# A change to a kernel

A Trainium2 kernel in Tile for eight cores. Each change is traced through the code before it is run; then its result is given, and at the end why.

## The inputs

From the reference program:

~~~python
D_MODEL = 1024
BATCH = 1
SEQ = 1024
DEPTH = 1
PLE_DIM = 256
D_FF = 2816
HG_HEADS = 8
HG_DK = 128
HG_DV = 128
HG_WIDTH = HG_HEADS * HG_DK
HG_VWIDTH = HG_HEADS * HG_DV
CHUNK = 64
POOL_WINDOWS = (2, 4, 8, 16)
POOL_GROUPS = 4
POOL_CH = 128
POOL_WIDTH = POOL_GROUPS * POOL_CH
IN_SIZES = (HG_WIDTH, HG_WIDTH, HG_VWIDTH, HG_VWIDTH, POOL_WIDTH, D_MODEL, D_MODEL)
IN_COLS = HG_WIDTH * 2 + HG_VWIDTH * 2 + POOL_WIDTH + 2 * D_MODEL
EPS = 1e-6
kernel_name = "hybrid_hgrn2_pool_macaron_block"
_drawn_inputs = setup_float32
def setup_float32(seed: int = 0) -> dict:
    key = jax.random.key(0)
    ks = jax.random.split(key, 26)
    L = DEPTH
    return {
        "x": jax.random.normal(ks[0], (BATCH, SEQ, D_MODEL), jnp.float32),
        "p": jax.random.normal(ks[1], (DEPTH, BATCH, SEQ, PLE_DIM), jnp.float32),
        "ffn1_norm": _gain(ks[2], (L, D_MODEL)),
        "ffn1_w1": _normal(ks[3], (L, D_MODEL, D_FF), D_MODEL),
        "ffn1_w3": _normal(ks[4], (L, D_MODEL, D_FF), D_MODEL),
        "ffn1_w2": _normal(ks[5], (L, D_FF, D_MODEL), D_FF),
        "mix_norm": _gain(ks[6], (L, D_MODEL)),
        "w_in": _normal(ks[7], (L, D_MODEL, IN_COLS), D_MODEL),
        "hgrn_lb": 0.1 * jax.random.normal(ks[8], (L + 1, HG_WIDTH), jnp.float32),
        "hgrn_onorm": _gain(ks[9], (L, HG_VWIDTH)),
        "w_branch_a": _normal(ks[10], (L, HG_VWIDTH, D_MODEL), HG_VWIDTH),
        "pool_w": _normal(ks[11], (L, POOL_GROUPS, POOL_CH, POOL_CH), POOL_CH),
        "pool_scale": _gain(ks[12], (L, POOL_WIDTH)),
        "w_branch_b": _normal(ks[13], (L, POOL_WIDTH, D_MODEL), POOL_WIDTH),
        "w_out": _normal(ks[14], (L, D_MODEL, D_MODEL), D_MODEL),
        "ffn2_norm": _gain(ks[15], (L, D_MODEL)),
        "ffn2_w1": _normal(ks[16], (L, D_MODEL, D_FF), D_MODEL),
        "ffn2_w3": _normal(ks[17], (L, D_MODEL, D_FF), D_MODEL),
        "ffn2_w2": _normal(ks[18], (L, D_FF, D_MODEL), D_FF),
        "ple_norm": _gain(ks[19], (L, D_MODEL)),
        "ple_w_gate": _normal(ks[20], (L, D_MODEL, D_MODEL), D_MODEL),
        "ple_w_proj": _normal(ks[21], (L, PLE_DIM, D_MODEL), PLE_DIM),
        "ple_post_norm": _gain(ks[22], (L, D_MODEL)),
        "final_norm": _gain(ks[23], (D_MODEL,)),
    }
def setup_float32(seed=0):
    import zlib
    import numpy as np
    out = dict(_drawn_inputs(seed))
    spreads = {}
    factors = {'ffn1_norm': 6.679,
     'mix_norm': 4.826,
     'hgrn_lb': 8.0,
     'hgrn_onorm': 99.517,
     'pool_scale': 79.926,
     'ffn2_norm': 27.494,
     'ple_norm': 200.0,
     'ple_post_norm': 200.0,
     'final_norm': 24.628}
    for name, (base, spread) in spreads.items():
        noise = np.random.default_rng([zlib.crc32(name.encode()), seed]).standard_normal(out[name].shape)
        drawn = base * np.exp(spread * noise) if base else spread * noise
        out[name] = __import__('jax').numpy.asarray(drawn.astype(out[name].dtype))
    for name, factor in factors.items():
        out[name] = (out[name] * factor).astype(out[name].dtype)
    return out
def setup_inputs():
    return {k: jnp.asarray(v).astype(jnp.bfloat16) for k, v in setup_float32(0).items()}
~~~

## The kernel

This version passes the check below. Parts that the changes do not touch are left out, as marked.

~~~python
import numpy as np
import ml_dtypes
import concourse.bass as bass
from concourse import mybir
from concourse.libnrt import PhysicalAddress
from concourse.replica_groups import get_dma_mask_from_physical, logical_to_physical_core_id
from concourse.kernels.custom_comms.operand import DstId, remote_transfer
BF = mybir.dt.bfloat16
F32 = mybir.dt.float32
ACT = mybir.ActivationFunctionType
OP = mybir.AluOpType
P = 128
EPS = 1e-6
GROUP = [list(range(8))]
NFF = 11
WINDOWS = (2, 4, 8, 16)
def input_shard_spec():
    ab = ("core_a", "core_b")
    return {
        "x": (None, ab, None),
        "p": (None, None, ("core_a", "core_b", "hbm"), None),
        "ffn1_w1": (None, None, "hbm"),
# ... lines 23 to 35 left out
NM = 8
def _shared_consts():
    s = np.arange(P)[:, None]
    t = np.arange(P)[None, :]
    parts = [np.eye(P), s <= t]
    for b in (64, 32, 16):
        ref = (t // (2 * b)) * 2 * b + b - 1
        parts.append(np.where(t > ref, (s > ref) & (s <= t), (s > t) & (s <= ref)))
    ref = (t // 16) * 16 + 7
    parts.append(1.0 * ((s > ref) & (s <= t)) - 1.0 * ((s > t) & (s <= ref)))
    parts.append(s > t)
    parts.append((s // 16 == t // 16) & (s <= t))
    return np.concatenate([np.asarray(a, np.float32) for a in parts], axis=1).astype(ml_dtypes.bfloat16)
NRANK = 6 * P + 3
# ... lines 50 to 66 left out
def kernel(tc, ins, outs):
    nc = tc.nc
    pe, act, dve, pool_e, sp = nc.tensor, nc.scalar, nc.vector, nc.gpsimd, nc.sync
    out = outs[0]
    cst_d = nc.inline_tensor(_shared_consts(), name="cst_tab")
    rk_d = nc.inline_tensor(_rank_consts(), name="rank_tab")
    ENG = mybir.EngineType
# ... lines 74 to 79 left out
    ):
        def K(name, shape, dt=BF, tag=None):
            return kp.tile(shape, dt, name=name, tag=tag or name)
        def lg(name, shape, dt=F32):
            return pb.tile(list(shape), dt, name=name, tag="lg")
        def sm(name, shape, dt=F32):
            return ps.tile(list(shape), dt, name=name, tag="sm")
        DEPTH = 3
        CLAMP = float(np.exp(80.0))
        def mm(o, l, r, start, stop):
            pe.matmul(o, lhsT=l, rhs=r, start=start, stop=stop)
# ... lines 91 to 93 left out
        xn = K("xn0", [P, 2, 1024], tag="xn")
        pool_e.dma_start(out=vec[:], in_=ins["ffn1_norm"][0].rearrange("(k c) -> k c", c=P))
        for c in range(2):
            for h in range(2):
# ... lines 98 to 105 left out
        SW = 4 * P + 4 + 32
# ... lines 107 to 110 left out
        def ld(out, in_):
            after, gate_on[0] = gate_on[0], None
            d = sp.dma_start(out=out, in_=in_)
            dep = lambda x: tc.add_manual_dep(d.ins, x.ins.name, mybir.DependencyInfo(
                mybir.DependencyClass.Sync, mybir.DependencyReason.DATA))
            if len(inflight) >= 6:
                dep(inflight[-(DEPTH if len(inflight) > 9 else 6)])
            if after is not None:
                dep(after)
            inflight.append(d)
        def bcast_row(dst, src):
            ld(dst, src.partition_broadcast(P).rearrange("q o c -> q (o c)"))
        lbr = K("lbr", [P, 2, 512], tag="qs")
        def small_loads():
            sp.dma_start(out=vec2[0:8, :], in_=ins["mix_norm"][0].rearrange("(k c) -> k c", c=P))
            sp.dma_start(out=vec2[8:16, :], in_=ins["ffn2_norm"][0].rearrange("(k c) -> k c", c=P))
            sp.dma_start(out=vec2[16:18, :], in_=ins["pool_scale"][0].rearrange("(k c) -> k c", c=P))
# ... lines 128 to 141 left out
        def load_down(n):
            a2 = ins["ffn%d_w2" % n][0]
            w2 = []
            for c in range(6):
                nk = 2 if c < 5 else 1
                t = K("w2_%d_%d" % (n, c), [P, nk, 1024], tag="w2_%d" % c)
                ld(t[:], a2[c * 256:c * 256 + nk * P, :].rearrange("(k p) c -> p k c", p=P))
                w2.append(t)
            return w2
# ... lines 151 to 159 left out
        def load_win(n, tags):
            w = 256 if n == "u" else 512
            cw = w // len(tags)
            ts = []
            for i, tag in enumerate(tags):
                t = K("win_%s%d" % (n, i), [P, 8, cw], tag=tag)
                step = 4 if cw == 512 else 8
                for kk in range(0, 8, step):
                    ld(t[:, kk:kk + step, :], wi[kk * P:(kk + step) * P, bass.ds(hb * w + (off[n] + i * cw), cw)].rearrange("(k p) c -> p k c", p=P))
                ts.append(t)
            return ts
        pool_e.memset(cst[:, 0, :], 0.0)
        pool_e.affine_select(out=cst[:, 0, :], in_=cst[:, 0, :], pattern=[[-1, P]], compare_op=OP.not_equal,
                             fill=1.0, base=0, channel_multiplier=1)
        onB = K("onB", [P, 512])
        win = {"f": load_win("f", ["win_f"])}
        ident = cst[:, 0, :]
        CP, CLEV, CD, CS, MSK = 1, slice(1, 5), 5, 6, 7
# ... lines 178 to 188 left out
        S = K("S", [P, 8, P])
# ... lines 190 to 194 left out
        dve.memset(S[:, 4:8], 0.0)
        onec, mhalf = st[:, 13:14], st[:, 14:15]
        act.activation(st[:, 12:13], onec, ACT.Copy)
        def vbc(r0, n, w):
            return vecT[:, r0:r0 + n].unsqueeze(2).to_broadcast([P, n, w])
        def hs_(h):
            return slice(h * P, (h + 1) * P)
# ... lines 202 to 206 left out
        with cc_cm as cc:
            sem_i = [0]
            def next_sem():
                sem_i[0] += 1
                return cc.sems[sem_i[0] - 1]
            def swap(*pairs):
                sems = [next_sem() for _ in pairs]
                for arm in tc.SwitchCoreId([ENG.Pool], n=128):
                    pa = PhysicalAddress.from_phys(arm.pa.phys ^ 1)
                    for sem, (dst, src) in zip(sems, pairs):
                        cc.remote_dma_fused([remote_transfer(
                            dst_ids=[DstId(rid=pa.rid, pnc=pa.pnc)], dma_engine_mask=0xFFFF,
                            remote_sem=sem.sem, src=src, dst=dst)])
                for sem, (dst, src) in zip(sems, pairs):
                    cc.wait_inc(sem, 16, acquire=[dst])
            def gather(dsts, srcs):
                sems = [[next_sem() for _ in range(2)] for _ in srcs]
                for arm in tc.SwitchCoreId([ENG.Pool], n=256):
                    rank, parity = arm.logical % 8, arm.pa.node_id % 2
                    base = arm.logical % 128 - rank
                    phys = [logical_to_physical_core_id(base + r, parity) for r in range(8)]
                    assert phys[rank] % 128 == arm.pa.phys % 128
                    masks = [get_dma_mask_from_physical(phys[r] % 128, phys[0] % 128) for r in range(8)]
                    for (near, far), dst, src in zip(sems, dsts, srcs):
                        if rank:
                            pa = PhysicalAddress.from_phys(phys[0])
                            cc.remote_dma_fused([remote_transfer(
                                dst_ids=[DstId(rid=pa.rid, pnc=pa.pnc)], dma_engine_mask=masks[rank],
                                remote_sem=(near if rank < 4 else far).sem, src=src, dst=dst[:, rank - 1, :])])
                        else:
                            cc.wait_inc(near, sum(m.bit_count() for m in masks[1:4]), acquire=[dst[:, 0:3, :]])
                            cc.wait_inc(far, sum(m.bit_count() for m in masks[4:]), acquire=[dst[:, 3:7, :]])
            def rpow(dst, mean):
                dve.tensor_scalar(dst, mean, EPS, None, OP.add)
                n = dst.shape[-1]
                pool_e.tensor_tensor(dst, dst, mhalf if n == 1 else mhalf.to_broadcast([P, n]), OP.pow)
            dgs = {}
            def r_diag(i, h):
                dg = wk.tile([P, 2, P], BF, name="dg", tag="dg")
                dve.tensor_scalar(dg[:, 0], ident, rcol[:, i, h:h + 1], None, OP.mult)
                dve.scalar_tensor_tensor(dg[:, 1], ident, rcol[:, i, h:h + 1], dg[:, 0], OP.mult, OP.subtract)
                dgs[h] = dg
            def r_bcast(h, rs):
                for n in range(2):
                    mm(rs[:, hs_(h)], onesf[:], dgs[h][:, n], n == 0, n == 1)
            def r_store(rs):
                act.activation(rbc[:, 0, :], rs[:, 0:256], ACT.Copy)
                act.activation(rbc[:, 1, :], rs[:, 0:256], ACT.Copy, scale=0.5)
# ... lines 255 to 258 left out
            def sq_x(h, c):
                sq = wk.tile([P, 512], BF, name="sqx", tag="sq3")
                act.activation(sq[:], xn[:, h, c * 512:(c + 1) * 512], ACT.Square, scale=1.0 / 32,
                               accum_out=st[:, h * 2 + c:h * 2 + c + 1])
# ... lines 263 to 287 left out
            def up_mm(w1, w3, m, pp, hs, which=(0, 1), ks=range(8), first=True, last=7):
                c = min(m // 2, 4)
                o = (m - 2 * c) * P
                for i in which:
                    w = (w1, w3)[i]
                    for k in ks:
                        mm(pp[:, i, hs], w[c][:, k, o:o + P], hT[:, k, hs], first and k == 0, k == last)
            pend = []
            def up_flush():
                while pend:
                    m, ab, sl, gT = pend.pop(0)
                    dve.tensor_tensor(gT[:, m, :], ab[:, 1, :], sl[:], OP.mult)
            def up_evac(m, pp, gT):
                ab = wk.tile([P, 2, 256], F32, name="ab", tag="ab")
                dve.tensor_tensor(ab[:], pp[:], rbc[:], OP.mult)
                sl = wk.tile([P, 256], F32, name="sl", tag="sl")
                act.activation(sl[:], ab[:, 0, :], ACT.Silu)
                up_flush()
                pend.append((m, ab, sl, gT))
            def new_pp():
                return sm("up", [P, 2, 256])
            ALL = slice(0, 256)
# ... lines 310 to 337 left out
            def send(acc, h, ch, snd, scale):
                cs = slice(ch * 4, ch * 4 + 4)
                sent[0] = act.activation(snd[:, h, cs, :], acc[:], ACT.Copy, scale=scale)
                if ch == 1:
                    swap(*[(r_x1[h * 2 + c][:], snd[:, h, c * 4:c * 4 + 4, :]) for c in range(2)])
            def keep(acc, h, ch, resid, xres, scale):
                cs = slice(ch * 4, ch * 4 + 4)
                if scale == 1.0:
                    dve.tensor_tensor(xres[:, h, cs, :], acc[:], resid[:, h, cs, :], OP.add)
                else:
                    dve.scalar_tensor_tensor(xres[:, h, cs, :], acc[:], scale, resid[:, h, cs, :], OP.mult, OP.add)
            sqs = {}
            sent = [None]
            def take(h, ch, xres, g0, add=True, n_act=0, square=True):
# ... lines 352 to 359 left out
                sq = wk.tile([P, 4, P], BF, name="nsq", tag="nsq")
# ... lines 361 to 363 left out
            def ss_mm(h, rs):
                for ch in range(2):
                    for d in range(4):
                        mm(rs[:, 256 + h:257 + h], sqs[h, ch][:, d, :], oneb[:], ch == 0 and d == 0, ch == 1 and d == 3)
            snd = K("snd1", [P, 2, 8, P], tag="xn")
            def down(h):
                def part(acc, ch, ms):
                    for d in range(4):
                        ds = slice((ch * 4 + d) * P, (ch * 4 + d + 1) * P)
                        for m in ms:
                            mm(acc[:, d, :], w2[m // 2][:, m % 2, ds], gT[:, m, hs_(h)], m == 0 and d == 0, m == NFF - 1 and d == 3)
# ... lines 375 to 410 left out
            def nat(w, h, n):
                t = sm("nat", [P, n])
                for k in range(8):
                    mm(t[:], hT[:, k, hs_(h)], w[:, k, :], k == 0, k == 7)
                return t
            rs = lg("rs", (P, 512))
            def r_col(i, h, rs):
                rpow(rcol[:, i, h:h + 1], rs[:, 256 + h:257 + h])
# ... lines 419 to 469 left out
            ES = K("ES", [P, 2, 512])
            kn = K("kn", [P, 2, 512])
            ke = K("ke", [P, 2, 512])
            E = K("E", [P, 8, 4, P], tag="win_f")
            Ep = K("Ep", [P, 2, 8, P], tag="w2_0")
            tot = K("tot", [P, 8], F32)
            UA = K("UA", [P, 4, P], F32, tag="UA")
            stt = K("stt", [P, SW])
            def sums():
                act.activation(kn[:], lf[:], ACT.Exp)
                dve.tensor_scalar(kn[:], kn[:], -1.0, 1.0, OP.mult, OP.add)
                for h in range(2):
                    sp_ = sm("sfx", [P, 512])
                    mm(sp_[:], cst[:, CS, :], lf[:, h], True, True)
                    act.activation(ES[:, h], sp_[:], ACT.Exp)
                    dve.tensor_tensor(ke[:, h], kn[:, h], ES[:, h], OP.mult)
                totp = sm("totp", [P, 8])
                for n in range(8):
                    mm(totp[:, n:n + 1], lf[:, n // 4, (n % 4) * P:(n % 4 + 1) * P], cst[:, CP, P - 1:P], True, True)
                act.activation(tot[:], totp[:], ACT.Exp)
# ... lines 490 to 493 left out
            def r05(n):
                return rbc[:, 1:2, :].to_broadcast([P, n, 256])
# ... lines 496 to 500 left out
            def dmat(h, e):
                dp = sm("dp", [P, 4, P])
                mm(dp[:], lf[:, h, e * P:(e + 1) * P], cst[:, CLEV, :], True, True)
                act.activation(E[:, h * 4 + e], dp[:], ACT.Exp)
            def ddiag(h):
                dp = sm("dp", [P, 4, P])
                for e in range(4):
                    mm(dp[:, e, :], lf[:, h, e * P:(e + 1) * P], cst[:, CD, :], True, True)
                for i, sgn in enumerate((1.0, -1.0)):
                    act.activation(Ep[:, i, h * 4:h * 4 + 4, :], dp[:], ACT.Exp, scale=sgn)
# ... lines 511 to 562 left out
            def og_mm(h, cols=range(2)):
                if h not in ogps:
                    ogps[h] = sm("ogp", [P, 512])
                for c in cols:
                    for k in range(8):
                        mm(ogps[h][:, c * 256:(c + 1) * 256], hT[:, k, hs_(h)], win["og"][c][:, k, :], k == 0, k == 7)
            def og_act(h):
                act.activation(tog[:, h], ogps[h][:], ACT.Tanh, scale=rh[:, h:h + 1])
                act.activation(sog[:, h], ogps[h][:], ACT.Copy, scale=rh[:, h:h + 1])
            def og_pool(h):
                pool_e.tensor_tensor(sog[:, h], sog[:, h], onB[:], OP.mult)
            def og_dve(h):
                dve.scalar_tensor_tensor(sog[:, h], tog[:, h], 1.0, sog[:, h], OP.add, OP.mult)
            hb_pool, hb_dve = [e_.partition_id() % 2 for e_ in (pool_e, dve)]
            pst_p, pst_d, pst_t = [
                r_st[:].rearrange("p (j h) c -> p h j c", h=2)[:, bass.ds(b_, 1)].rearrange("p o j c -> p (o j) c")
# ... lines 579 to 587 left out
            def state_coefs():
                pool_e.tensor_tensor(tmp[:], pst_p[:, 0:3, 512:516], actB[:, 0], OP.mult)
                pool_e.tensor_tensor(tmp[:], tmp[:], actB[:, 1], OP.add)
                pool_e.tensor_tensor(cf[:, 1, :], actB[:, 0, 1, :], tmp[:, 2, :], OP.mult)
                pool_e.tensor_tensor(cf[:, 0, :], actB[:, 0, 0, :], tmp[:, 2, :], OP.mult)
                pool_e.tensor_tensor(cf[:, 0, :], cf[:, 0, :], tmp[:, 1, :], OP.mult)
                pool_e.tensor_tensor(*bcl(1, pst_p))
            dmat(1, 1)
            og_mm(0, range(1))
# ... lines 597 to 604 left out
            KQ = [KQ01[:, 0], KQ01[:, 1], K("KQ2", [P, 8, P], tag="w2_5")[:]]
# ... lines 606 to 624 left out
            def gate_mul(t):
                for c in range(2):
                    dve.tensor_tensor(xga[:, c].rearrange("p (a b) -> p a b", a=2), t[c][:], r05(2), OP.mult)
            def gate_tanh(dst):
                for c in range(2):
                    act.activation(dst[:, c * 2:c * 2 + 2, :].rearrange("p a b -> p (a b)"), xga[:, c], ACT.Tanh)
# ... lines 631 to 665 left out
            for h in range(2):
                o_ps = lg("o_ps", (P, 4, P))
                ops.append(o_ps)
                for e in range(4):
# ... lines 670 to 672 left out
                    mm(o_ps[:, e, :], qt[:, h * 4 + e, :], (S0b if h == 0 else Sm)[:, e, :], False, True)
            pool_e.tensor_tensor(hl[:], pst_p[:, 0:3, 516:548], prev[:].unsqueeze(2).to_broadcast([P, 3, 32]), OP.mult)
            for jj in (1, 2):
                pool_e.tensor_tensor(hl[:, 0], hl[:, 0], hl[:, jj], OP.add)
            pool_e.tensor_tensor(pl[:, :, 0:16], pl[:, :, 0:16], hl[:, 0].rearrange("p (g t) -> p g t", g=2), OP.add)
            og_pool(1)
            for h in range(2):
                og_dve(h)
            def head_norm(h):
                for e in range(4):
                    sq = wk.tile([P, P], BF, name="osq", tag="osq")
                    act.activation(sq[:], ops[h][:, e, :], ACT.Square, scale=128.0 ** -0.5, accum_out=so[:, h, e:e + 1])
                rpow(so[:, h], so[:, h])
            otps = {}
            def head_out(h):
                for e in range(4):
                    dve.scalar_tensor_tensor(og[:, h, e, :], ops[h][:, e, :], so[:, h, e:e + 1], sog[:, h, e * P:(e + 1) * P], OP.mult, OP.mult)
            def head_send(h):
                otp = sm("otp", [P, 4, P], BF)
                for e in range(4):
                    pe.transpose(otp[:, e, :], og[:, h, e, :], ident)
                dve.tensor_copy(osnd[:, h], otp[:])
                swap((r_o[:, h], osnd[:, h]))
            def mix():
                mp = sm("mix", [P, 2, 256])
                for g in range(2):
                    mm(mp[:, g, :], pw[:, g, :], pl[:, g, :], True, True)
                for g in range(2):
                    sent[0] = act.activation(osm[:, g, :], mp[:, g, :], ACT.Copy, scale=vecT[:, 24 + g:25 + g])
                swap((r_m[:], osm[:]))
# ... lines 703 to 726 left out
            gate_mul(gbp)
            gate_tanh(sgb)
            t2 = K("t2", [P, 4, 256], F32, tag="w2_3")
            yb = [sm("yb", [P, 2, 256]) for _ in range(2)]
            for c in range(4):
                cs = hs_(c)
                for k in range(4):
                    mm(yb[c // 2][:, c % 2, :], wb[:, k, cs], osm[:, k, :] if k < 2 else r_m[:, k - 2, :], k == 0, k == 3)
            for c in range(4):
                dve.scalar_tensor_tensor(t2[:, c, :], sgb[:, c, :], 1.0, yb[c // 2][:, c % 2, :], OP.add, OP.mult)
            ya = [lg("ya", (P, 4, P)) for _ in range(2)]
            def ya_mm(h, src, k0, cs=range(4)):
                for c in cs:
                    for k in range(4):
                        mm(ya[h][:, c, :], wa[:, k0 + k, hs_(c)], src[:, h, k, :], (k0, c, k) == (0, 0, 0), (k0, c, k) == (4, 3, 3))
            def y_out(h):
                t1 = wk.tile([P, 4, P], F32, name="ty1", tag="ab")
                dve.scalar_tensor_tensor(t1[:], sga[:, :, hs_(h)], 1.0, ya[h][:], OP.add, OP.mult)
                dve.tensor_tensor(yT[:, :, hs_(h)], t1[:], t2[:, :, hs_(h)], OP.add)
            ya_mm(0, osnd, 0)
            ya_mm(1, osnd, 0, range(2))
            ya_mm(0, r_o, 4)
            y_out(0)
            ya_mm(1, osnd, 0, range(2, 4))
            ya_mm(1, r_o, 4)
            y_out(1)
            ep = []
            def ep_mm(n, ks):
                if n == len(ep):
                    ep.append(sm("ep", [P, 512]))
                for k in ks:
                    mm(ep[n][:], pT[:, k, :], wp[:, k, n * 512:(n + 1) * 512], k == 0, k == 1)
            def wout(h):
                accs = [sm("acc", [P, 4, P]) for _ in range(2)]
                def part(ch, ks):
                    for k in ks:
                        for d in range(4):
                            mm(accs[ch][:, d, :], wo[:, k, (ch * 4 + d) * P:(ch * 4 + d + 1) * P], yT[:, k, hs_(h)], k == 0 and d == 0, k == 3 and d == 3)
                for ch in range(2):
                    part(ch, range(4))
                    send(accs[ch], h, ch, snd2, 0.5)
                    if h == 0:
                        keep(accs[ch], 0, ch, x1, x2, 0.5)
                    else:
                        take(0, ch, x2, 16, n_act=1, square=False)
                        if ch == 1:
                            for c in range(2):
                                keep(accs[c], 1, c, x1, x2, 0.5)
            wout(0)
            wout(1)
            gate_on[0] = sent[0]
            for t, l in zip((w1n, w3n), load_up(2, (2, 3, 4))):
                t.extend(l)
            w2n = load_down(2)
            bcast_row(gpost[:], ins["ple_post_norm"][0:1, :])
            bcast_row(gple[:], ins["ple_norm"][0:1, :])
            bcast_row(gfin[:], ins["final_norm"].rearrange("(o c) -> o c", o=1))
            for ch in range(2):
                act.activation(sqs[0, ch][:], x2[:, 0, ch * 4:ch * 4 + 4, :], ACT.Square)
            ev = K("ev", [P, 1024], tag="kT")
            for n in range(2):
                ep_mm(n, range(2))
            ex = K("ex", [P, 1024], F32, tag="win_v")
            for n in range(2):
                act.activation(ex[:, n * 512:(n + 1) * 512], ep[n][:], ACT.Copy)
            x2b = K("x2b", [P, 2, 8, P], tag="xT")
            gT = K("gT2", [P, NFF, 256], tag="gT")
            NS = 4
            pps = [lg("up", (P, 2, 256)) if m == 2 else new_pp() for m in range(NS)]
            rs = lg("rs", (P, 512))
            for ch in range(2):
                take(1, ch, x2, 16, n_act=1)
            for h in range(2):
                for ks in (range(4), (5, 6, 7, 4)):
                    for m in range(3):
                        up_mm(w1n, w3n, m, pps[m], hs_(h), (0,), ks, last=4)
                for m in range(NS):
                    up_mm(w1n, w3n, m, pps[m], hs_(h), (1,) if m < 3 else (0, 1))
                    if m == 1:
                        ss_mm(h, rs)
                        r_col(2, h, rs)
                        r_diag(2, h)
            pps.append(new_pp())
            for h in range(2):
                r_bcast(h, rs)
            r_store(rs)
            up_mm(w1n, w3n, NS, pps[NS], ALL)
            for m in range(NS + 1):
                up_evac(m, pps[m], gT)
            for m in range(NS + 1, NFF):
                pp = new_pp()
                up_mm(w1n, w3n, m, pp, ALL)
                up_evac(m, pp, gT)
                if m == 5:
                    for n in range(2):
                        sq = wk.tile([P, 512], BF, name="sqe", tag="sq3")
                        act.activation(sq[:], ex[:, n * 512:(n + 1) * 512], ACT.Square, scale=1.0 / 32, accum_out=st[:, 9 + n:10 + n])
                if m == 6:
                    dve.tensor_tensor(st[:, 6:7], st[:, 9:10], st[:, 10:11], OP.add)
                    rpow(st[:, 8:9], st[:, 6:7])
                if m == 7:
                    dve.tensor_scalar(st[:, 8:9], st[:, 8:9], 0.5, None, OP.mult)
                if m in (8, 9):
                    act.activation(x2b[:, m - 8], x2[:, m - 8], ACT.Copy)
            up_flush()
            dve.scalar_tensor_tensor(ev[:], ex[:], st[:, 8:9], gpost[:], OP.mult, OP.mult)
            wg = []
            for i in range(4):
                t = K("wg%d" % i, [P, 8, 256], tag=("w1_0", "w3_0", "w1_1", "w3_1")[i])
                ld(t[:], ins["ple_w_gate"][0][:, i * 256:(i + 1) * 256].rearrange("(k p) c -> p k c", p=P))
                wg.append(t)
            w2 = w2n
            osd = K("osd", [P, 2, 512], tag="sga")
            x3 = K("x3", [P, 1024], F32, tag="win_q")
            h3 = K("h3", [P, 1024], tag="qs")
            h3T = K("h3T", [P, 8, P], tag="kn")
            s3 = K("s3", [P, 8], F32)
            def down2(c0, w, other):
                tok = bass.ds(P - phb * P if other else phb * P, P)
                dp = sm("dn", [P, w])
                for m in range(NFF):
                    mm(dp[:], gT[:, m, tok], w2[m // 2][:, m % 2, c0:c0 + w], m == 0, other and m == NFF - 1)
                if not other:
                    x2v = x2b[:].rearrange("p h d t -> p d h t")
                    hsel = bass.ds(phb, 1)
                    n = w // P
                    for i in range(n):
                        mm(dp[:, i * P:(i + 1) * P], x2v[:, c0 // P + i, hsel, :].rearrange("p o t -> p (o t)"), ident, False, i == n - 1)
                return dp
            for n in range(2):
                dp = down2(n * 512, 512, True)
                act.activation(osd[:, n, :], dp[:], ACT.Copy)
                swap((r_x3[n], osd[:, n, :]))
            cuts = (0, 256, 512, 768, 896, 1024)
            qr = [slice(a, b) for a, b in zip(cuts, cuts[1:])]
            gp = [lg("gp", (P, 256)) if i < 2 else sm("gp", [P, qr[i].stop - qr[i].start]) for i in range(5)]
            def gate(i, ks):
                for k in ks:
                    w = wg[min(i, 3)][:, k, :]
                    mm(gp[i][:], h3T[:, k, :], w if i < 3 else w[:, hs_(i - 3)], k == 0, k == 7)
            def x3_q(q, dp):
                qs_ = slice(q * 256, (q + 1) * 256)
                dve.tensor_tensor(x3[:, qs_], dp[:], r_x3[q // 2][:, (q % 2) * 256:(q % 2) * 256 + 256], OP.add)
                dve.tensor_tensor(h3[:, qs_], x3[:, qs_], gple[:, qs_], OP.mult)
                sq = wk.tile([P, 512], BF, name="sq3", tag="sq3")
                act.activation(sq[:, 0:256], x3[:, qs_], ACT.Square, scale=1.0 / 16, accum_out=s3[:, q:q + 1])
            def tr_q(q):
                h3p = sm("h3p", [P, 2, P], BF)
                for d in range(2):
                    pe.transpose(h3p[:, d, :], h3[:, (q * 2 + d) * P:(q * 2 + d + 1) * P], ident)
                dve.tensor_copy(h3T[:, q * 2:q * 2 + 2, :], h3p[:])
            def x3e(n):
                ns = slice(n * 512, (n + 1) * 512)
                dve.tensor_tensor(x3[:, ns], x3[:, ns], ev[:, ns], OP.add)
            x3_q(0, down2(0, 256, False))
            x3_q(1, down2(256, 256, False))
            tr_q(0)
            x3_q(2, down2(512, 256, False))
            tr_q(1)
            x3_q(3, down2(768, 256, False))
            tr_q(2)
            dve.scalar_tensor_tensor(s3[:, 4:5], s3[:, 0:1], 4 * EPS, s3[:, 1:2], OP.add, OP.add)
            gate(0, range(4))
            gate(1, range(4))
            dve.scalar_tensor_tensor(s3[:, 5:6], s3[:, 4:5], s3[:, 2:3], s3[:, 3:4], OP.add, OP.add)
            pool_e.tensor_tensor(s3[:, 5:6], s3[:, 5:6], mhalf, OP.pow)
            tr_q(3)
            for ks in (range(4, 6), range(6, 8)):
                for i in range(2):
                    gate(i, ks)
            for i in range(2, 5):
                gate(i, range(8))
            x3e(0)
            x3e(1)
            x4 = K("x4", [P, 1024], F32, tag="x1")
            th = K("th", [P, 1024], tag="xn")
            xg = K("xg", [P, 1024], tag="win_v")
            s4 = K("s4", [P, 8], F32)
            def th_q(i):
                act.activation(th[:, qr[i]], gp[i][:], ACT.Tanh, scale=s3[:, 5:6])
            def sq_q(n, ns):
                sq = wk.tile([P, 512], BF, name="sq4", tag="sq3")
                act.activation(sq[:, 0:ns.stop - ns.start], x4[:, ns], ACT.Square, scale=1.0 / 32, accum_out=s4[:, n:n + 1])
            def xg_h(eng, n):
                n2 = slice(n * 512, (n + 1) * 512)
                eng.tensor_tensor(xg[:, n2], x4[:, n2], gfin[:, n2], OP.mult)
            def mul(i):
                dve.tensor_tensor(th[:, qr[i]], th[:, qr[i]], ev[:, qr[i]], OP.mult)
            def add(i):
                dve.tensor_tensor(x4[:, qr[i]], x3[:, qr[i]], th[:, qr[i]], OP.add)
            for i in range(3):
                th_q(i)
            mul(0)
            mul(1)
            add(0)
            sq_q(0, qr[0])
            add(1)
            xg_h(pool_e, 0)
            th_q(3)
            th_q(4)
            mul(2)
            add(2)
            mul(3)
            mul(4)
            add(3)
            add(4)
            sq_q(1, qr[1])
            sq_q(2, slice(512, 896))
            sq = wk.tile([P, 512], BF, name="sq4", tag="sq3")
            dve.scalar_tensor_tensor(sq[:, 0:P], x4[:, qr[4]], 1.0 / 1024, x4[:, qr[4]], OP.mult, OP.mult, accum_out=s4[:, 3:4])
            dve.scalar_tensor_tensor(s4[:, 4:5], s4[:, 3:4], EPS, s4[:, 0:1], OP.add, OP.add)
            dve.scalar_tensor_tensor(s4[:, 5:6], s4[:, 4:5], s4[:, 1:2], s4[:, 2:3], OP.add, OP.add)
            pool_e.tensor_tensor(s4[:, 5:6], s4[:, 5:6], mhalf, OP.pow)
            xg_h(dve, 1)
            res = K("res", [P, 2, 512], tag="yT")
            for n in range(2):
                ns = slice(n * 512, (n + 1) * 512)
                dve.tensor_scalar(res[:, n], xg[:, ns], s4[:, 5:6], None, OP.mult)
            gather([every[:, 0], every[:, 1]], [res[:, 0], res[:, 1]])
        with tc.If(pid == 0):
            for n in range(2):
                o = out[0, :, n * 512:(n + 1) * 512]
                sp.dma_start(out=o[0:P, :], in_=res[:, n])
            for n in range(2):
                o = out[0, :, n * 512:(n + 1) * 512]
                for a, b in ((1, 4), (4, 8)):
                    sp.dma_start(out=o[a * P:b * P, :].rearrange("(r p) f -> p r f", p=P), in_=every[:, n, a - 1:b - 1, :])
~~~

## The check

Each version is built for the chip and then run in the instruction-level simulator with its race detector on. The run must end, and the outputs must be finite and agree with the reference within bounds. A version can fail by a data race, a semaphore race, a deadlock, NaN or inf, wrong values, a read of memory that it has not written, or a refusal by the build. The simulator fills memory that was never written with NaN and refuses most reads of bytes that still belong to an earlier tile. Tile gives a tile its slot at its first write; tiles of one tag take their slots in the order in which the code first writes them, while other ready work may be reordered; a deadlock over slots is found when the kernel is built.

## Change 1, to the kernel above

~~~diff
--- before.py
+++ after.py
@@ -930,18 +930,18 @@
             mul(4)
             add(3)
             add(4)
+            dve.scalar_tensor_tensor(s4[:, 4:5], s4[:, 0:1], EPS, s4[:, 1:2], OP.add, OP.add)
             sq_q(1, qr[1])
             sq_q(2, slice(512, 896))
             sq = wk.tile([P, 512], BF, name="sq4", tag="sq3")
             dve.scalar_tensor_tensor(sq[:, 0:P], x4[:, qr[4]], 1.0 / 1024, x4[:, qr[4]], OP.mult, OP.mult, accum_out=s4[:, 3:4])
-            dve.scalar_tensor_tensor(s4[:, 4:5], s4[:, 3:4], EPS, s4[:, 0:1], OP.add, OP.add)
-            dve.scalar_tensor_tensor(s4[:, 5:6], s4[:, 4:5], s4[:, 1:2], s4[:, 2:3], OP.add, OP.add)
-            pool_e.tensor_tensor(s4[:, 5:6], s4[:, 5:6], mhalf, OP.pow)
+            dve.scalar_tensor_tensor(s4[:, 5:6], s4[:, 4:5], s4[:, 2:3], s4[:, 3:4], OP.add, OP.add)
+            dve.tensor_tensor(s4[:, 6:7], s4[:, 5:6], mhalf, OP.pow)
             xg_h(dve, 1)
             res = K("res", [P, 2, 512], tag="yT")
             for n in range(2):
                 ns = slice(n * 512, (n + 1) * 512)
-                dve.tensor_scalar(res[:, n], xg[:, ns], s4[:, 5:6], None, OP.mult)
+                dve.tensor_scalar(res[:, n], xg[:, ns], s4[:, 6:7], None, OP.mult)
             gather([every[:, 0], every[:, 1]], [res[:, 0], res[:, 1]])
         with tc.If(pid == 0):
             for n in range(2):
~~~

### Trace

1. Hunk by hunk.
 - After `add(4)`, a new VectorE line writes `s4[:, 4:5]` from `s4[:, 0:1]`, `EPS` and `s4[:, 1:2]`. It stands above `sq_q(1, qr[1])`.
 - The two old combining lines and the GpSimd `pow` in place on `s4[:, 5:6]` go.
 - A line writes `s4[:, 5:6]` from columns 4, 2 and 3. A VectorE `pow` writes `s4[:, 6:7]` from `s4[:, 5:6]` and `mhalf`.
 - The `res` scale now reads `s4[:, 6:7]`.
 No PSUM bank, semaphore, tag or tile shape changes.

2. Columns of `s4`. `s4 = K("s4", [P, 8], F32)` is eight fp32 columns, 32 bytes per partition, so column 6 (bytes 24 to 27) is in bounds. `K` uses `tag or name`, so the tag is `"s4"`, and no other printed tile takes it. No memset of `s4` is printed between its creation and its uses.

3. Who writes each column, in code order? `sq_q(n, ns)` ends with `accum_out=s4[:, n:n + 1]`.
 - `sq_q(0, qr[0])` stands after `add(0)` and writes column 0, bytes 0 to 3.
 - `sq_q(1, qr[1])` writes column 1, bytes 4 to 7.
 - `sq_q(2, slice(512, 896))` writes column 2.
 - The VectorE square writes column 3 by `accum_out=s4[:, 3:4]`.
 These are the only writers of columns 0 to 3.

4. Does the moved line have both its inputs? In the new order the code runs `add(3)`, `add(4)`, then `dve.scalar_tensor_tensor(s4[:, 4:5], s4[:, 0:1], EPS, s4[:, 1:2], OP.add, OP.add)`, then `sq_q(1, qr[1])`. Column 0 is written: `sq_q(0, qr[0])` came first, and Tile adds the ACT-to-DVE wait for that dependency. Column 1 is not: its one writer comes on the next line.

5. Could Tile put `sq_q(1, qr[1])` in front of the moved line, so that column 1 holds its sum? Tile tracks dependencies from the order in which the code traces accesses. The read of bytes 4 to 7 is traced first and the ACT write second, so the pair is a write after a read, and the ACT write must wait for the VectorE read. The reordering that would help is forbidden. No schedule fills column 1 in time.

6. Might something else have filled those bytes? The tile is new, under a tag of its own, and its first write is column 0 from `sq_q(0, qr[0])`. That write covers only bytes 0 to 3 of each partition. Bytes 4 to 7 are thus memory that was never written under this tile, which the simulator holds as NaN. The neighbouring name `s3` is another tile with another tag, and its writes do not cover `s4`.

7. What would follow? Column 4 becomes column 0 plus EPS plus an unwritten value. Column 5 adds columns 2 and 3, column 6 is its power, and `res[:, n]` is `xg` times column 6. A NaN would therefore reach all of `res` and the `gather`, but the unwritten read is met first, at the moved line.

8. The second combining line, `dve.scalar_tensor_tensor(s4[:, 5:6], s4[:, 4:5], s4[:, 2:3], s4[:, 3:4], OP.add, OP.add)`: column 2 comes from `sq_q(2, ...)`, column 3 from the VectorE accumulator just above. Both writers precede it, so only column 4 is bad. The Trainium skill says of VectorE that a same-engine read after write is not made safe by the drain; Tile supplies that semaphore, and the line is outside `tile_critical`.

9. The `pow` on VectorE: `mhalf` is `st[:, 14:15]`, [P, 1] in SBUF, and column 5 is [P, 1] in SBUF. Both start at partition 0, so the two SBUF inputs share a quadrant and the skill's hang condition for differing quadrants is not met. `OP.pow` on VectorE is not described in the skill, and nothing printed refuses it; the finding does not depend on it.

10. The removed GpSimd `pow` carried the dependencies between column 5 and `res`. The new chain has its own: column 5 to column 6 to `dve.tensor_scalar(res[:, n], xg[:, ns], s4[:, 6:7], None, OP.mult)`. Column 6 is written before its read, so the rename is consistent.

11. Weighing. The one fault is the read of `s4[:, 1:2]` before `sq_q(1, qr[1])` writes it, and it holds on every schedule because the dependency order fixes it. NaN in the output would be its later effect. The forecast is a failure through a read of memory never written, with NaN as the alternative way it may be reported.

Verdict before the run: it reads memory that it has not written, or goes out of bounds (chance of passing: 2 in 100).

### Result

The version read memory that it had not written, or went out of bounds.

~~~text
concourse.bass_interp.WorkerFailure: Worker process crashed during simulation: 3 (exit code 1), 5 (exit code 1), 6 (exit code 1)
Worker 3 raised RuntimeError: Attempt to read data for sbuf tensor s4_3781 (id: 224) accessed memory that's uninitialized
(The other workers' errors are in this exception's `raised`, and on stderr.)
~~~

## Trying a fix

Steps 4 to 6 of the trace found this fault: the new line reads `s4[:, 1:2]` above its only writer, `sq_q(1, qr[1])`. The message, raised by worker 3, names `s4_3781` and uninitialized memory. A repair must place the early sum after that writer, still ahead of the last square.

~~~diff
--- before.py
+++ after.py
@@ -931,6 +931,6 @@
             add(3)
             add(4)
+            sq_q(1, qr[1])
             dve.scalar_tensor_tensor(s4[:, 4:5], s4[:, 0:1], EPS, s4[:, 1:2], OP.add, OP.add)
-            sq_q(1, qr[1])
             sq_q(2, slice(512, 896))
             sq = wk.tile([P, 512], BF, name="sq4", tag="sq3")
~~~

Column 1 is now written by `sq_q(1, qr[1])` before the VectorE sum reads it, and columns 2 and 3 still precede the second sum. Tile supplies the waits. No tile, tag or semaphore is added. The remaining risk is the power on VectorE, which the first fault hid: the build or the simulator might treat it otherwise than on GpSimd. Its operands are plain [P, 1] columns, so a pass is likely. Chance of passing: 87 in 100.

The patched version stopped with an error in the simulator.

~~~text
concourse.bass_interp.WorkerFailure: Worker process crashed during simulation: 3 (exit code 1), 4 (exit code 1)
Worker 3 raised NotImplementedError: DVE TensorTensor wait:S[DVE_88]>=211 out=[dt.float32@s4_3781_set+6:[[8, 128], [1, 1]]] in=[dt.float32@s4_3781_set+5:[[8, 128], [1, 1]], dt.float32@st_185_set+14:[[16, 128], [1, 1]]] op=AluOpType.pow  update:S[DVE_88]++1 layer=timed_kernel: pow has no VectorE implementation on trn2 (neuron-cc rejects it); use GpSimd
(The other workers' errors are in this exception's `raised`, and on stderr.)
~~~

### A second try, on top of the first

The run shows that the first fault is gone: column 1 is written in time, and another fault that it hid now shows. Worker 3 stops at the VectorE instruction with output `s4_3781_set+6`, inputs `s4_3781_set+5` and `st_185_set+14`, and `op=AluOpType.pow`. These are `s4[:, 6:7]`, `s4[:, 5:6]` and `mhalf`, so the line is `dve.tensor_tensor(s4[:, 6:7], s4[:, 5:6], mhalf, OP.pow)`. The message says that pow has no VectorE implementation on trn2 and names GpSimd instead. Change 1 moved this power from `pool_e` to `dve`, and step 9 let it through. The repair must return the engine alone; column 6, its reader and the early sum can stay. The other printed powers, in `rpow` and on `s3[:, 5:6]`, already use `pool_e`.

~~~diff
--- before.py
+++ after.py
@@ -937,5 +937,5 @@
             dve.scalar_tensor_tensor(sq[:, 0:P], x4[:, qr[4]], 1.0 / 1024, x4[:, qr[4]], OP.mult, OP.mult, accum_out=s4[:, 3:4])
             dve.scalar_tensor_tensor(s4[:, 5:6], s4[:, 4:5], s4[:, 2:3], s4[:, 3:4], OP.add, OP.add)
-            dve.tensor_tensor(s4[:, 6:7], s4[:, 5:6], mhalf, OP.pow)
+            pool_e.tensor_tensor(s4[:, 6:7], s4[:, 5:6], mhalf, OP.pow)
             xg_h(dve, 1)
             res = K("res", [P, 2, 512], tag="yT")
~~~

The power runs on GpSimd, as the original did with the same [P, 1] operands in SBUF; only its output column differs. Tile orders the VectorE sum before it and the VectorE scale of `res` after it, so the change of engine brings no unguarded access. The sum holds the same terms in another order, a rounding difference in fp32. No count or space total changes, and the gather lines are untouched, so little risk is left. Chance of passing: 96 in 100.

The patched version passed the check.

The run confirms both patches together; the patched version was not run on a chip. They cure the faults: column 1 is written before its read, and the power runs on GpSimd. Given up is the all-VectorE tail, and the early sum, though still above the last two squares, now stands below `sq_q(1, qr[1])`. The code shows another place: that call needs only `add(1)`, so it could stand higher. The first try's "so a pass is likely" was wrong: [P, 1] operands do not make the power legal on VectorE.

## Why change 1 failed

Tile takes dependencies from the traced order, so a read traced above its column's one writer stays above it; the rule comes from Tile's ordering and the printed code. Before the change both combining lines stood below all four column writers.

The second rule comes from the simulator's message: on trn2 `pow` has no VectorE implementation and belongs on GpSimd, and the change had taken it off `pool_e`.

The message also says that neuron-cc rejects the power on VectorE, so change 1 as written would not reach a chip. With the power on GpSimd, a chip would still be harmed by the first fault (not run): column 4 would take leftover SBUF bytes in place of the sum of squares for `qr[1]`, and that value scales all of `res`.

The trace in hindsight. The forecast was right, by the right cause; steps 4 and 5 decided it and hold. Step 11 is false where it says "The one fault": the power on VectorE was a second, hidden by the first. Step 9 left open whether that power is accepted, and the first try's run settled it against the change: the build let it through, and the simulator refused it. The first result settles the doubt in step 11 over the report: the unwritten read is named itself, not a later NaN. Step 9 takes the shape and place of `st` from left-out lines; the cause of the first fault rests on printed lines alone.

To carry over. When a combining line is moved up to shorten a tail, list each column it reads and find that column's writer above the new place; Tile keeps a read and a write of the same bytes in traced order, so it will not bring the later write in front of the read. When a line also changes engine, check that the new engine implements its operation: a first fault can hide that second one.
